# One hybrid transformer layer: spatial gating, rotary attention, convolutional feed-forward

A Trainium2 kernel in Tile, and a series of changes to it. Each change is traced through the code, then its result is given.

The kernel splits each fp32 operand into a high and a low float32r part, and `mm3` forms a product from three matmuls that accumulate in PSUM. The input projection runs as 28 block products in a loop over `n`, with `in_add` and `in_prep` preparing operands several products ahead and `in_evac` combining the banks into `u` and `zb`. `z_step` normalises `zb` block by block into `znh` and `znl`, which `gmlp` multiplies with `wsh` and `wsl`; `wo_low` projects the gated result, and value, key, query, attention and feed-forward stages follow. SBUF tiles come from tags with fixed slot counts, among them 24 for `pg`, 12 for `w`, 3 for `L` and 2 for `raw`. The code runs under `tc.manual_schedule()`, so each engine takes its instructions as written, and Tile adds the waits between engines and for slots.

## The inputs

The reference program's inputs, by name, type and shape:

~~~text
x: float32 [1, 1024, 1024]
p: float32 [1, 1, 1024, 256]
positions: int32 [1, 1024]
w_in: float32 [1, 1024, 2560]
ln_z_g: float32 [1, 512]
ln_z_b: float32 [1, 512]
w_s: float32 [1, 8, 128, 128]
b_s: float32 [1, 8, 128]
w_o: float32 [1, 1024, 1024]
ln1_g: float32 [1, 1024]
ln1_b: float32 [1, 1024]
w_ff_a: float32 [1, 1024, 2816]
w_ff_b: float32 [1, 1024, 2816]
conv_w: float32 [1, 3, 2816]
conv_b: float32 [1, 2816]
w_ff_down: float32 [1, 2816, 1024]
ln2_g: float32 [1, 1024]
ln2_b: float32 [1, 1024]
w_ple_gate: float32 [1, 1024, 1024]
b_ple_gate: float32 [1, 1024]
w_ple_in: float32 [1, 256, 1024]
ln3_g: float32 [1, 1024]
ln3_b: float32 [1, 1024]
~~~

## The kernel

This version passes the check below. Parts that the changes do not touch are left out, as marked.

~~~python
import collections
import math
from contextlib import ExitStack
import concourse.bass as bass
import concourse.tile as tile
from concourse import mybir
from concourse._compat import with_exitstack
import concourse._compat as _compat
def _warn_once_fixed(msg, *args, **kwargs):
    kwargs.pop("level", None)
    pass
_compat.warn_once_per_call_stack = _warn_once_fixed
_compat.log.warn_once_per_call_stack = _warn_once_fixed
try:
    import concourse.bass as _b
    _b.log.warn_once_per_call_stack = _warn_once_fixed
except Exception:
    pass
F32 = mybir.dt.float32
F32R = mybir.dt.float32r
I32 = mybir.dt.int32
AF = mybir.ActivationFunctionType
OP = mybir.AluOpType
PSUM = bass.MemoryType.PSUM
DRAM = bass.MemoryType.DRAM
S = 1024
DM = 1024
NT = S // 128
KB = DM // 128
H = 8
DH = 64
DFF = 2816
NF = DFF // 128
NG = NF // 2
DPLE = 256
ALPHA = 2.0 ** 0.25
EPS = 1e-5
NEG = -1e30
INV_FREQ = [1.0, 0.1939227432012558, 0.03760603070259094, 0.007292664609849453,
            0.0014142135623842478, 0.00027424818836152554, 5.3182957344688475e-05,
            1.0313385246263351e-05]
MAGIC = 12582912.0
TWO_PI = (6.28125, 0.0019350051879882812, 3.0199159819567e-07)
PI_CLAMP = 3.1415925
@with_exitstack
def hybrid_layer(ctx, tc, x, xT, pT, pos, w_in, ln_z_g, ln_z_b, w_sT, b_sT, w_o,
# ... lines 47 to 49 left out
    PE, ACT, DVE, POOL, SP = nc.tensor, nc.scalar, nc.vector, nc.gpsimd, nc.sync
    ctx.enter_context(tc.manual_schedule())
    consts = ctx.enter_context(tc.tile_pool(name="consts", bufs=1))
    pool = ctx.enter_context(tc.tile_pool(name="pool", bufs=1))
    small = ctx.enter_context(tc.tile_pool(name="small", bufs=2))
    dram = ctx.enter_context(tc.tile_pool(name="dram", bufs=1, space=DRAM))
    def big(shape, dt, name):
        return pool.tile(shape, dt, name=name, tag="L", bufs=3)
    def page(shape, dt, name):
        return pool.tile(shape, dt, name=name, tag="pg", bufs=24)
    def wpage(shape, dt, name):
        return pool.tile(shape, dt, name=name, tag="w", bufs=12)
    def rawpage(shape):
        return pool.tile(shape, F32, name="raw", tag="raw", bufs=2)
    psR = ctx.enter_context(tc.tile_pool(name="psR", bufs=1, space=PSUM, side="right"))
    psL, n_t, n_d = [], [0], [0]
    def psum_left(name):
        close_psum()
        cm = tc.tile_pool(name=name, bufs=2, space=PSUM)
        psL.extend([cm.__enter__(), cm])
    def close_psum():
        if psL:
            psL[1].__exit__(None, None, None)
            psL.clear()
    def ps1(tag):
        if tag == "T":
            tag = ("D1", "B", "B")[n_t[0] % 3]
            n_t[0] += 1
        if tag == "P":
            return psL[0].tile([128, 512], F32, name=tag, tag=tag, bufs=4)
        if tag in ("S", "O"):
            return psL[0].tile([128, 512], F32, name=tag, tag=tag, bufs=2)
        return psR.tile([128, 512], F32, name=tag, tag=tag, bufs=2 if tag == "B" else 1)
    def psA(name):
        return psL[0].tile([128, 1024], F32, name=name, tag="A", bufs=2)
    def psB(name):
        return ps1("B")
    def psD(name):
        n_d[0] += 1
        return ps1(f"D{(n_d[0] + 1) % 2}")
    def copy(eng, dst, src):
        if eng is ACT:
            ACT.activation(dst, src, AF.Copy)
        else:
            eng.tensor_copy(dst, src)
    def split(hi, lo, src, hi_eng=ACT, lo_eng=DVE):
        copy(hi_eng, hi, src)
        lo_eng.tensor_tensor(lo, src, hi.bitcast(F32), OP.subtract)
    def load_w(src, shape, name, hi_eng=ACT, lo_eng=POOL, parts=1, alloc=wpage):
        raw = rawpage(shape)
        hi = alloc(shape, F32R, name + "h")
        lo = alloc(shape, F32R, name + "l")
        n = shape[1] // parts
        for q in range(parts):
            SP.dma_start(raw[:, q * n:(q + 1) * n], src[:, q * n:(q + 1) * n])
        for q in range(parts):
            sl = slice(q * n, (q + 1) * n)
            split(hi[:, sl], lo[:, sl], raw[:, sl], hi_eng, lo_eng)
        return hi, lo
    def mm3(ps, sh, sl, mh, ml, first, last):
        PE.matmul(ps, sh, mh, start=first, stop=False)
        PE.matmul(ps, sh, ml, start=False, stop=False)
        PE.matmul(ps, sl, mh, start=False, stop=last)
    def bcast(dst, vec, n, eng=SP):
        eng.dma_start(dst, bass.AP(tensor=vec.tensor, offset=vec.offset, ap=[[0, 128], [1, n]]))
        return dst
    ctx.callback(close_psum)
    psum_left("psA1")
    ident = consts.tile([128, 128], F32, name="ident")
    mask = consts.tile([128, S], F32, name="mask")
    posi = consts.tile([128, NT], I32, name="posi")
    inv = consts.tile([128, 8], F32, name="inv")
    bs = consts.tile([128, H], F32, name="bs")
    cw = consts.tile([128, NF, 4], F32, name="cw")
    warm = wpage([128, 512], mybir.dt.bfloat16, "warm")
    DVE.memset(warm, 0.0)
    neghalf = consts.tile([128, 1], F32, name="neghalf")
    POOL.memset(neghalf, -0.5)
    negone = consts.tile([128, 2], F32, name="negone")
    POOL.memset(negone, -1.0)
    cos_t = consts.tile([128, NT, 8], F32, name="cos_t")
    sin_t = consts.tile([128, NT, 8], F32, name="sin_t")
    def ln_stats(src, n, eps=EPS):
        nch = n // 512
        st = small.tile([128, 2, 6], F32, name="st", bufs=2)
        for c in range(nch):
            DVE.bn_stats(st[:, c, :], src[:, c * 512:(c + 1) * 512])
        return ln_rs(st[:, 0:nch, :], eps)
    def ln_rs(st, eps):
        mv = small.tile([128, 2], F32, name="mv", bufs=3)
        DVE.bn_aggr(mv, st)
        rs = small.tile([128, 1], F32, name="rs", bufs=3)
        POOL.tensor_scalar(rs, mv[:, 1:2], eps, None, op0=OP.add)
        POOL.tensor_tensor(rs, rs, neghalf, OP.pow)
        return mv, rs
    def ln_dve(dst, src, mv, rs, g_bc, b_bc):
        DVE.scalar_tensor_tensor(dst, src, mv[:, 0:1], g_bc, op0=OP.subtract, op1=OP.mult)
        DVE.scalar_tensor_tensor(dst, dst, rs[:, 0:1], b_bc, op0=OP.mult, op1=OP.add)
    def ln_act_pool(dst, src, mv, rs, g_bc, b_bc):
        nb = small.tile([128, 1], F32, name="nb", bufs=2)
        DVE.scalar_tensor_tensor(nb, mv[:, 0:1], -1.0, rs, op0=OP.mult, op1=OP.mult)
        ACT.activation(dst, src, AF.Identity, bias=nb[:, 0:1], scale=rs[:, 0:1])
        POOL.tensor_tensor(dst, dst, g_bc, OP.mult)
        POOL.tensor_tensor(dst, dst, b_bc, OP.add)
    x1acc_d = dram.tile([NT, 128, DM], F32, name="x1acc_d")
    x1_d = dram.tile([NT, 128, DM], F32, name="x1_d")
    hid_d = dram.tile([NG, 128, 7, 512], F32, name="hid_d")
    xr, xh, xl, wr = {}, {}, {}, {}
    def load_x(kh, th, k):
        kk, c = divmod(k, 2)
        if c == 0:
            xr[kh, th, kk] = page([128, 2, 512], F32, "xr")
        SP.dma_start(xr[kh, th, kk][:, c, :], xT[kh, th, :, k, :])
    def load_win(g, kh, k):
        kk, c = divmod(k, 2)
        if c == 0:
            wr[g, kh, kk] = wpage([128, 2, 512], F32, "wr")
        SP.dma_start(wr[g, kh, kk][:, c, :], w_in[g, 2 * kh + kk, :, c, :])
    def blk4(d, a, b, k):
        return d[a, b, k // 2][:, k % 2, :]
    def split_x(kh, tp):
        h = xh[kh, tp] = page([128, 4, 256], F32R, "xh")
        l = xl[kh, tp] = page([128, 4, 256], F32R, "xl")
        for kk in range(2):
            src = xr[kh, tp // 2, kk][:, :, (tp % 2) * 256:(tp % 2 + 1) * 256]
            split(h[:, 2 * kk:2 * kk + 2], l[:, 2 * kk:2 * kk + 2], src, ACT, POOL)
    def xs(a, k, i):
        return a[k // 4, i // 2][:, k % 4, (i % 2) * 128:(i % 2 + 1) * 128]
    class Loader:
        def __init__(self, srcs, shape, name, lo_eng=POOL):
            self.srcs, self.shape, self.name, self.lo_eng = srcs, shape, name, lo_eng
            self.done = []
        def load(self, n=1):
            for _ in range(n):
                self.done.append(load_w(self.srcs[len(self.done)], self.shape, self.name, lo_eng=self.lo_eng))
        def __getitem__(self, k):
            return self.done[k]
    def group(g, lo_eng=DVE):
        return Loader([w_in[g, s] for s in range(4)], [128, 2, 512], "wi", lo_eng)
    for k in range(4):
        load_win(3, 0, k)
        load_x(0, 0, k)
    for k in range(4):
        load_win(3, 1, k)
        load_x(1, 0, k)
    for k in range(4):
        load_x(0, 1, k)
        load_x(1, 1, k)
        load_win(4, 0, k)
    for k in range(4):
        load_win(4, 1, k)
    gbz = page([128, 2, 512], F32, "gbz")
    bcast(gbz[:, 0, :], ln_z_g, 512)
    bcast(gbz[:, 1, :], ln_z_b, 512)
    SP.dma_start(ident, c_id)
    SP.dma_start(bs, b_sT)
    SP.dma_start(posi, pos)
    bcast(inv, c_inv, 8)
    SP.dma_start(cw, conv)
    SP.dma_start(mask, c_mask)
    wsr = rawpage([128, H, 128])
    SP.dma_start(wsr, w_sT)
    u = big([128, NT, 512], F32, "u")
    znh = big([128, NT, 512], F32R, "znh")
    znl = big([128, NT, 512], F32R, "znl")
    zb = [page([128, 2, 512], F32, "z") for _ in range(4)]
    ch, s3 = [], []
    aop, bop = {}, {}
    def in_quads(k):
        return ([blk4(xr, kh, th, k) for th, kh in ((0, 0), (0, 1), (1, 0), (1, 1))]
                + [blk4(wr, g, kh, k) for kh, g in ((0, 3), (0, 4), (1, 3), (1, 4))])
    def in_add(n):
        if n >= 28:
            return
        p, k = divmod(n, 4)
        a11, a12, a21, a22, b11, b12, b21, b22 = in_quads(k)
        if p == 2 and k % 2 == 0:
            ch.append(page([128, 2, 512], F32, "ch"))
        if p == 4 and k % 2 == 0:
            s3.append(rawpage([128, 2, 512]))
        c = ch[k // 2][:, k % 2, :] if p >= 2 else None
        if p == 2:
            POOL.tensor_tensor(c, a21, a22, OP.add)
            DVE.tensor_tensor(b11, b12, b11, OP.subtract)
        elif p == 3:
            POOL.tensor_tensor(c, c, a11, OP.subtract)
            DVE.tensor_tensor(b11, b22, b11, OP.subtract)
        elif p == 4:
            POOL.tensor_tensor(s3[k // 2][:, k % 2, :], a11, a21, OP.subtract)
            DVE.tensor_tensor(b12, b22, b12, OP.subtract)
        elif p == 5:
            POOL.tensor_tensor(b21, b21, b11, OP.subtract)
        elif p == 6:
            POOL.tensor_tensor(c, a12, c, OP.subtract)
    def in_prep(n):
        if n >= 28:
            return
        p, k = divmod(n, 4)
        a11, a12, a21, a22, b11, b12, b21, b22 = in_quads(k)
        c = ch[k // 2][:, k % 2, :] if p >= 2 else None
        d = s3[k // 2][:, k % 2, :] if p == 4 else None
        A = aop[n] = page([128, 2, 512], F32R, "aop")
        B = bop[n] = (wpage if n % 5 < 2 else page)([128, 2, 512], F32R, "bop")
        split(A[:, 0], A[:, 1], (a11, a12, c, c, d, a22, c)[p])
        split(B[:, 0], B[:, 1], (b11, b21, b11, b11, b12, b21, b22)[p], ACT, DVE if p < 2 else POOL)
    banks = {}
    def in_evac(p, t):
        b = banks[p][t]
        z0, z1, u0, u1 = zb[t // 2][:, t % 2, :], zb[2 + t // 2][:, t % 2, :], u[:, t, :], u[:, 4 + t, :]
        if p == 0:
            copy(ACT, z0, b)
        for q, dst, src in ((1, u0, z0), (2, z1, z0), (3, u1, z0), (3, z0, z1), (4, z1, z0), (4, u1, u1),
                            (5, u1, u1), (6, z0, z0)):
            if p == q:
                DVE.tensor_tensor(dst, src, b, OP.add)
        for q, dst in ((1, u0), (4, z1), (5, u1), (6, z0)):
            if p == q:
                ACT.activation(dst, dst, AF.Gelu)
        if p in (4, 6):
            z_new.append(t if p == 6 else 4 + t)
    z_new, z_prev = [], []
    def z_step():
        if z_prev:
            i, zz, stats = z_prev.pop()
            ln_dve(zz, zz, *stats, gbz[:, 0, :], gbz[:, 1, :])
            split(znh[:, i, :], znl[:, i, :], zz)
        if z_new:
            i = z_new.pop(0)
            zz = zb[i // 2][:, i % 2, :]
            z_prev.append((i, zz, ln_stats(zz, 512)))
    wt = psA("zA")
    for _ in range(10):
        PE.matmul(wt[:, 0:512], warm[:, 0:128], warm, start=True, stop=True)
    for n in range(4):
        in_prep(n)
    WOL = Loader([w_o[4 + k] for k in range(4)], [128, 1024], "wol", POOL)
    for n in range(28):
        p, k = divmod(n, 4)
        if k == 0:
            if p % 2 == 0:
                pa = [psA("zA"), psA("zA")]
                banks[p] = [pa[t // 2][:, (t % 2) * 512:(t % 2 + 1) * 512] for t in range(4)]
            else:
                banks[p] = [psB("zB"), psB("zB"), psD("zD"), psD("zD")]
        A, B = aop.pop(n), bop.pop(n)
        for t in range(4):
            ts = slice(t * 128, (t + 1) * 128)
            mm3(banks[p][t], A[:, 0, ts], A[:, 1, ts], B[:, 0], B[:, 1], k == 0, k == 3)
        if p:
            in_evac(p - 1, k)
        in_add(n + 5)
        in_prep(n + 4)
        if n == 8:
            POOL.affine_select(wsr, wsr, pattern=[[0, H], [1, 128]], compare_op=OP.is_ge, fill=0.0,
                               base=0, channel_multiplier=-1)
            wsh = wpage([128, H, 128], F32R, "wsh")
            wsl = wpage([128, H, 128], F32R, "wsl")
            split(wsh, wsl, wsr)
        if n > 20:
            z_step()
    for t in range(4):
        in_evac(6, t)
    z_step()
    def dense_pair(j, W, pa):
        for k in range(KB):
            mh = W[k // 2][0][:, k % 2, :]
            ml = W[k // 2][1][:, k % 2, :]
            for t in range(2):
                i = 2 * j + t
                mm3(pa[:, t * 512:(t + 1) * 512], xs(xh, k, i), xs(xl, k, i), mh, ml, k == 0, k == KB - 1)
            yield
    def run(gen):
        for _ in gen:
            pass
    def gmlp(ch):
        for g in range(H):
            ps = (psB if g % 2 else psD)("gps")[:, 0:256]
            psv = ps.rearrange("p (c d) -> p c d", c=4)
            cs, gs = slice(4 * ch, 4 * ch + 4), slice(g * 64, (g + 1) * 64)
            mm3(psv, wsh[:, g, :], wsl[:, g, :], znh[:, cs, gs], znl[:, cs, gs], True, True)
            uv = u[:, cs, gs]
            DVE.scalar_tensor_tensor(uv, psv, bs[:, g:g + 1], uv, op0=OP.add, op1=OP.mult)
            yield
    gms = {}
    def gm_T(i):
        gt = psB("gt")
        for k in range(4):
            PE.transpose(gt[:, k * 128:(k + 1) * 128], u[:, i, k * 128:(k + 1) * 128], ident)
        gm = page([128, 2, 512], F32R, "gm")
        split(gm[:, 0, :], gm[:, 1, :], gt)
        gms[i] = gm
    def wo_mm(ps, a, hf, WO):
        cs = slice(hf * 512, (hf + 1) * 512)
        for k in range(4):
            mm3(ps, a(0, k), a(1, k), WO[k][0][:, cs], WO[k][1][:, cs], k == 0, k == 3)
    Wv = group(2)
    Wv.load(1)
    xrs = {}
    def wo_low(i):
        gm = gms.pop(i)
        xr = page([128, DM], F32, "xres")
        ACT.dma_start(xr, x[i * 128:(i + 1) * 128, :])
        for hf in range(2):
            ps = psD("wops")
            wo_mm(ps, lambda hl, k: gm[:, hl, k * 128:(k + 1) * 128], hf, WOL)
            xsl = xr[:, hf * 512:(hf + 1) * 512]
            DVE.scalar_tensor_tensor(xsl, xsl, ALPHA, ps, op0=OP.mult, op1=OP.add)
        for q in list(xrs):
            ACT.dma_start(x1acc_d[q], xrs.pop(q))
        xrs[i] = xr
    run(gmlp(1))
    WOL.load(4)
    gm_T(4)
    gm_T(5)
    wo_order = [4, 5, 6, 7, 0, 1, 2, 3]
    for n, i in enumerate(wo_order):
        if n == 3:
            run(gmlp(0))
            gm_T(0)
            gm_T(1)
        wo_low(i)
        if n < 2 or 3 < n < 6:
            gm_T(wo_order[n + 2])
        if n < 2:
            z_step()
            z_step()
        if n == 4:
            Wv.load(1)
        split_x(n % 2, n // 2)
    Wv.load(2)
    for q in list(xrs):
        ACT.dma_start(x1acc_d[q], xrs.pop(q))
    rp = page([128, 3, NT, 8], F32, "rp")
    posf, ang, nn = rp[:, 0, 0, :], rp[:, 1], rp[:, 2]
    DVE.tensor_copy(posf, posi)
    DVE.tensor_tensor(ang, posf[:, :, None].to_broadcast([128, NT, 8]),
                      inv[:, None, :].to_broadcast([128, NT, 8]), OP.mult)
    for sc in (1024.0, 1.0):
        DVE.tensor_scalar(nn, ang, 1.0 / (2.0 * math.pi * sc), MAGIC, op0=OP.mult, op1=OP.add)
        DVE.tensor_scalar(nn, nn, -MAGIC, None, op0=OP.add)
        for cc in TWO_PI:
            DVE.scalar_tensor_tensor(ang, nn, -cc * sc, ang, op0=OP.mult, op1=OP.add)
    DVE.tensor_scalar(ang, ang, PI_CLAMP, -PI_CLAMP, op0=OP.min, op1=OP.max)
    ACT.activation(sin_t, ang, AF.Sin)
    DVE.tensor_scalar(nn, ang, -1.0, None, op0=OP.mult)
    DVE.tensor_tensor(nn, nn, ang, OP.max)
    DVE.tensor_scalar(nn, nn, -1.0, math.pi / 2, op0=OP.mult, op1=OP.add)
    ACT.activation(cos_t, nn, AF.Sin)
    KE = big([128, 4, S], F32R, "KE")
    KO = big([128, 4, S], F32R, "KO")
    VL = big([128, 4, H, 128], F32R, "VL")
    VP = {}
    def vs(kb):
        if kb < 4:
            return VL[:, kb]
        if kb not in VP:
            VP[kb] = page([128, H, 128], F32R, "VP")
        return VP[kb]
    W = Wv
    Wk = group(1)
    for j in range(4):
        pa = psA("vps")
        run(dense_pair(j, W, pa))
        if j == 1:
            Wk.load(2)
        if j == 3:
            Wk.load(2)
        for t in range(2):
            v = vs(2 * j + t)
            split(v[:, :, 0:64], v[:, :, 64:128], pa[:, t * 512:(t + 1) * 512].rearrange("p (h d) -> p h d", h=H))
    def rope(tok, j):
        tv = tok.rearrange("p a (h d) -> p a h d", h=H)
        cb = cos_t[:, 2 * j:2 * j + 2, None, :].to_broadcast([128, 2, H, 8])
        sb = sin_t[:, 2 * j:2 * j + 2, None, :].to_broadcast([128, 2, H, 8])
        r = page([128, 4, 2, H, 8], F32, "rt")
        x1 = tv[:, :, :, 0:8]
# ... lines 426 to 432 left out
    def tok_T(tok, t, tag="B"):
        kt = ps1(tag)
        for k in range(4):
            PE.transpose(kt[:, k * 128:(k + 1) * 128], tok[:, t, k * 128:(k + 1) * 128], ident)
        return kt.rearrange("p (a b) -> p a b", a=4)
    def k_post(j, tok, t):
        kt = tok_T(tok, t)
        ts = slice((2 * j + t) * 128, (2 * j + t + 1) * 128)
        copy(ACT, KE[0:64, :, ts], kt[0:64])
        copy(ACT, KO[64:128, :, ts], kt[64:128])
        DVE.tensor_tensor(KE[64:128, :, ts], kt[0:64], KE[0:64, :, ts].bitcast(F32), OP.subtract)
        DVE.tensor_tensor(KO[0:64, :, ts], kt[64:128], KO[64:128, :, ts].bitcast(F32), OP.subtract)
    QE, QO, QL = {}, {}, {}
    def q_post(j, t):
# ... lines 447 to 453 left out
        ts = slice(t * 128, (t + 1) * 128)
        copy(ACT, qe[0:64, :, ts], kt[0:64])
        copy(ACT, qo[64:128, :, ts], kt[64:128])
        copy(ACT, qo[0:64, :, ts], kt[64:128])
        def rest():
            copy(DVE, qe[64:128, :, ts], kt[0:64])
            DVE.tensor_tensor(ql[0:64, :, ts], kt[0:64], qe[0:64, :, ts].bitcast(F32), OP.subtract)
            DVE.tensor_tensor(ql[64:128, :, ts], kt[64:128], qo[64:128, :, ts].bitcast(F32), OP.subtract)
        return rest
    W = Wk
    Wq = group(0)
    post = None
    for j in range(4):
        pa = psA("kps")
        g = dense_pair(j, W, pa)
        if post is not None:
            for t in range(2):
                for _ in range(5 - 3 * t):
# ... lines 472 to 474 left out
        if j == 1:
            Wq.load(2)
        if j == 3:
            Wq.load(2)
        tok = page([128, 2, 512], F32, "tok")
        ACT.activation(tok.rearrange("p a b -> p (a b)"), pa, AF.Copy)
        rope(tok, j)
        post = (j, tok)
    W = Wq
    q_toks = {}
    def q_dense(j):
        tok = page([128, 2, 512], F32, "tok")
        for t in range(2):
            ps = ps1("O") if j == 1 and t == 1 else ps1("D0")
            i = 2 * j + t
            for k in range(KB):
                mm3(ps, xs(xh, k, i), xs(xl, k, i), W[k // 2][0][:, k % 2, :], W[k // 2][1][:, k % 2, :],
                    k == 0, k == KB - 1)
                if k % 2 == 1 and k < KB - 1:
# ... lines 494 to 509 left out
    WOU = []
    def load_wou():
        for k in range(4):
            raw = rawpage([128, DM])
            hi = wpage([128, DM], F32R, "wouh")
            lo = wpage([128, DM], F32R, "woul")
            WOU.append((hi, lo))
            SP.dma_start(raw, w_o[k])
            if k:
                yield
            for hf in range(2):
                cs = slice(hf * 512, (hf + 1) * 512)
                copy(ACT, hi[:, cs], raw[:, cs])
                yield
                POOL.tensor_tensor(lo[:, cs], raw[:, cs], hi[:, cs].bitcast(F32), OP.subtract)
            if k == 0:
                yield
# ... lines 527 to 542 left out
    def unit_out(I, h):
        st = unit_state.pop((I, h))
        o = st["o"]
        p, odd = divmod(h, 2)
        if h == 0:
            mixes[I] = wpage([128, 4, 256], F32, "mixf")
        r, r2 = (slice(64, 128), slice(0, 64)) if odd else (slice(0, 64), slice(64, 128))
        ot = small.tile([128, 256], F32, name="ot", bufs=1)
        copy(ACT, ot[r], o[r2, 0:256])
        mix = mixes[I][r, p, :]
        later.append(lambda: DVE.tensor_tensor(mix, o[r, 0:256], ot[r], OP.add))
    x1 = {}
    lnp = []
    def ln1_gen(i, quick):
        xr = x1[i]
        st = small.tile([128, 2, 6], F32, name="st", bufs=2)
        for c in range(2):
            DVE.bn_stats(st[:, c, :], xr[:, c * 512:(c + 1) * 512])
            if not quick:
                yield
        mv = small.tile([128, 2], F32, name="mv", bufs=3)
        DVE.bn_aggr(mv, st)
        rs = small.tile([128, 1], F32, name="rs", bufs=3)
        POOL.tensor_scalar(rs, mv[:, 1:2], EPS, None, op0=OP.add)
        POOL.tensor_tensor(rs, rs, neghalf, OP.pow)
        if quick:
            ln_dve(xr, xr, mv, rs, *lnp)
            SP.dma_start(x1_d[i], xr)
            return
        yield
        nb = small.tile([128, 1], F32, name="nb", bufs=2)
# ... lines 574 to 576 left out
        yield
        ACT.activation(xr, xr, AF.Identity, bias=nb[:, 0:1], scale=rs[:, 0:1])
        yield
        for par, op in ((lnp[0], OP.mult), (lnp[1], OP.add)):
            for hf in range(2):
                cs = slice(hf * 512, (hf + 1) * 512)
                POOL.tensor_tensor(xr[:, cs], xr[:, cs], par[:, cs], op)
                yield
                yield
        SP.dma_start(x1_d[i], xr)
    sides = []
    def advance():
        for g in list(sides):
            if next(g, "end") == "end":
                sides.remove(g)
    mix_hl = {}
    def mix_pages():
        return wpage([128, 4, 256], F32R, "mixh"), wpage([128, 4, 256], F32R, "mixl")
    def early_mix(I):
        mh, ml = mix_hl[I] = mix_pages()
        mf = mixes[I]
        copy(ACT, mh[:, 0:3], mf[:, 0:3])
        later.append(lambda: DVE.tensor_tensor(ml[:, 0:3], mf[:, 0:3], mh[:, 0:3].bitcast(F32), OP.subtract))
    def wo_up(I):
        if not lnp:
            lnp.append(bcast(page([128, DM], F32, "g1"), ln1_g, DM))
            lnp.append(bcast(page([128, DM], F32, "b1"), ln1_b, DM))
        mf = mixes.pop(I)
        mh, ml = mix_hl.pop(I, None) or mix_pages()
        for t in range(2):
            xr = x1[2 * I + t] = page([128, DM], F32, "x1")
            SP.dma_start(xr, x1acc_d[2 * I + t])
        for ps in ((slice(3, 4),) if I == 3 else (slice(0, 2), slice(2, 4))):
            copy(ACT, mh[:, ps], mf[:, ps])
            yield "stop"
            DVE.tensor_tensor(ml[:, ps], mf[:, ps], mh[:, ps].bitcast(F32), OP.subtract)
        if I < 3:
            yield "stop"
        for t in range(2):
            xr = x1[2 * I + t]
            ts = slice(t * 128, (t + 1) * 128)
            for hf in range(2):
                cs = slice(hf * 512, (hf + 1) * 512)
                ps = ps1("D1" if I == 3 and hf else "D0")
                for k in range(4):
                    mm3(ps, mh[:, k, ts], ml[:, k, ts], WOU[k][0][:, cs], WOU[k][1][:, cs], k == 0, k == 3)
                    if k < 3:
                        yield
                DVE.tensor_tensor(xr[:, cs], xr[:, cs], ps, OP.add)
                yield "stop"
            sides.append(ln1_gen(2 * I + t, I == 3))
    def s_chunks(I):
        out = []
        for part in range(2):
            n = (2 * I + part + 1) * 128
            out += [(part, c0, min(512, n - c0), c0 + 512 >= n) for c0 in range(0, n, 512)]
        return out
    def unit_S(I, h, chunk):
        part, c0, w_, last = chunk
        st = unit_state.setdefault((I, h), {})
        n = (2 * I + part + 1) * 128
        p, odd = divmod(h, 2)
        ts = slice(part * 128, (part + 1) * 128)
        q_hi = (QO if odd else QE)[I][:, p, ts]
        K = KO if odd else KE
        r = slice(64, 128) if odd else slice(0, 64)
        q_lo = QL[I][r, p, ts]
        if part == 0 and c0 == 0:
            st["den"] = small.tile([128, 2], F32, name="den", bufs=5)
            st["nmx"] = small.tile([128, 4], F32, name="nmx", bufs=5)
# ... lines 647 to 668 left out
        def ttr():
            DVE.tensor_tensor_reduce(dst, o, mask[:, m0:m0 + w_], op0=OP.add, op1=OP.min,
                                     accum_out=acc, scale=-1.0, scalar=prev)
        return ttr
    def unit_exp(I, h, part):
        st = unit_state[I, h]
        ACT.activation(st[part], st[part], AF.Exp, bias=st["m", part], scale=-1.0,
                       accum_out=st["den"][:, part:part + 1])
    def unit_norm(I, h):
        st = unit_state[I, h]
        rd = small.tile([128, 2], F32, name="rd", bufs=4)
        POOL.tensor_tensor(rd, st["den"], negone, OP.pow)
        for part in range(2):
            POOL.tensor_scalar(st[part], st[part], rd[:, part:part + 1], 1.0, op0=OP.mult, op1=OP.mult)
    def unit_T(I, h, m):
        st = unit_state[I, h]
        pp = ps1("T")
        blocks = [(0, 2 * m), (1, 2 * m)] + ([(0, 2 * m + 1)] if m < I else []) + [(1, 2 * m + 1)]
        for n, (part, kb) in enumerate(blocks):
            PE.transpose(pp[:, n * 128:(n + 1) * 128], st[part][:, kb * 128:(kb + 1) * 128], ident)
        w_ = len(blocks) * 128
        pt = page([128, 2, 512], F32R, "pt")
        copy(ACT, pt[:, 0, 0:w_], pp[:, 0:w_])
        later.append(lambda: DVE.tensor_tensor(pt[:, 1, 0:w_], pp[:, 0:w_], pt[:, 0, 0:w_].bitcast(F32),
                                               OP.subtract))
        return pt
# ... lines 695 to 699 left out
    def pump(k):
        for _ in range(k):
            while queue:
                r = next(queue[0], "end")
                if r != "end":
                    break
                queue.pop(0)
            if queue and r == "stop":
                return
    def attention(plan):
# ... lines 710 to 713 left out
        def flush(keep):
            while len(pending) > keep:
                a = pending.pop(0)
                unit_PV(*a)
                if a[2] == a[0]:
                    outs.append(a[:2])
        for n in range(-3, len(units)):
            if n in plan:
                plan[n]()
            news = []
            v = s_ptr
            if v < len(units) and v - n <= 3 and sum(pages_of[max(n, 0):v + 1]) <= 6:
                news = [(v, ch) for ch in s_chunks(units[v][0])]
                s_ptr += 1
            banks = units[n][0] + 1 if n >= 0 else 1
            for m in range(banks):
                take = -(-len(news) // (banks - m))
                ttrs = [unit_S(*units[v], ch) for v, ch in news[:take]]
                for f in ttrs + later:
                    f()
                later.clear()
                for d in [d for d in due if d[0] <= slot]:
                    due.remove(d)
                    d[2]()
                for v, ch in news[:take]:
                    if ch[3]:
                        due.append((slot + 1, "e", lambda v=v, p=ch[0]: unit_exp(*units[v], p)))
                        if ch[0] == 1:
                            due.append((slot + 2, "n", lambda v=v: unit_norm(*units[v])))
                news = news[take:]
                if n >= 0:
# ... lines 745 to 748 left out
                if posts and slot >= posts[0][0] and posts[0][1] in q_toks:
                    later.append(q_post(*posts.pop(0)[1:]))
                pump(rate[0])
                for o in outs:
# ... lines 753 to 766 left out
    class XOp:
        def __init__(self, alloc):
            self.hl = alloc()
        def dst(self, hl, j):
            cs = slice(j * 128, (j + 1) * 128)
            if len(self.hl) == 1:
                return [(self.hl[0][:, hl, :, cs], slice(0, 4))]
            return [(self.hl[2 * hl + c][:, :, cs], slice(2 * c, 2 * c + 2)) for c in range(2)]
        def mov(self, hl, k):
            if len(self.hl) == 1:
                return self.hl[0][:, hl, k, :]
            return self.hl[2 * hl + k // 2][:, k % 2, :]
    def op_big():
        return [big([128, 2, 4, 512], F32R, "xop")]
    def op_pages(alloc):
        return lambda: [alloc([128, 2, 512], F32R, "xop") for _ in range(4)]
    op_alloc = {"B11": op_big, "B21": op_big, "T2": op_big, "B22": op_pages(wpage),
                "T3": op_pages(page), "T1": op_pages(page), "T4": op_pages(page)}
    xops, tc12, tc34 = {}, {}, {}
    def t_pair(eng, j):
        e, o = x1[2 * j], x1[2 * j + 1]
        t = tc12[j] = page([128, DM], F32, "tc12")
        eng.tensor_tensor(t[:, 0:512], o[:, 0:512], e[:, 0:512], OP.subtract)
        eng.tensor_tensor(t[:, 512:1024], o[:, 512:1024], t[:, 0:512], OP.subtract)
    def t_pair2(eng, j):
        o = x1[2 * j + 1]
        t = tc34[j] = page([128, DM], F32, "tc34")
        eng.tensor_tensor(t[:, 0:512], o[:, 512:1024], o[:, 0:512], OP.subtract)
    def t_pair3(eng, j):
        e, t = x1[2 * j], tc34[j]
        eng.tensor_tensor(t[:, 512:1024], e[:, 512:1024], tc12[j][:, 512:1024], OP.subtract)
    def op_src(op, j):
        if op == "B11":
            return x1[2 * j][:, 0:512]
        if op == "B21":
            return x1[2 * j][:, 512:1024]
        if op == "B22":
            return x1[2 * j + 1][:, 512:1024]
        t = tc12 if op in ("T1", "T2") else tc34
        return t[j][:, 0:512] if op in ("T1", "T3") else t[j][:, 512:1024]
    def op_T(op, j, tag="B", defer=False):
# ... lines 808 to 814 left out
        his, los = xops[op].dst(0, j), xops[op].dst(1, j)
        for hi, sl in his:
            copy(ACT, hi, pv[:, sl])
        def sub():
            for (hi, sl), (lo, _) in zip(his, los):
                DVE.tensor_tensor(lo, pv[:, sl], hi.bitcast(F32), OP.subtract)
        if defer:
            later.append(sub)
        else:
            sub()
    def xt_gen():
        for j in range(2):
            for op in ("B11", "B21"):
                op_T(op, j, tag="S", defer=True)
                yield "stop"
# ... lines 830 to 845 left out
    def at_12():
        pump(20)
        sides.append(wou)
    def at_17():
        while next(wou, "end") != "end":
            pass
        rate[0] = 2
        queue.append(wo_up(0))
    def at_20():
        queue.append(wo_up(1))
    def at_25():
        rate[0] = 1
        queue.append(wo_up(2))
    attention({12: at_12, 17: at_17, 20: at_20, 25: at_25,
               30: lambda: queue.append(xt_gen()), 31: lambda: early_mix(3)})
    pump(100)
    raws = {}
    def load_raw(w, g, e):
        src = w_a if w == 0 else w_b
        r = rawpage([128, DM]) if e == 0 else wpage([128, DM], F32, "wraw")
        SP.dma_start(r, src[2 * g + e])
        raws[w, e] = r
    SEQ = ("A11", "A12", "S2", "S3", "A22", "S1", "S4")
    XOPS = ("B11", "B21", "T2", "T3", "T4", "T1", "B22")
    wops, s24 = {}, {}
    LO, HI = slice(0, 512), slice(512, 1024)
    def prep_s(w, eng):
        r0, r1 = raws[w, 0], raws[w, 1]
        t = s24[w] = page([128, DM], F32, "s24")
        eng.tensor_tensor(r0[:, LO], r0[:, LO], r1[:, LO], OP.subtract)
        eng.tensor_tensor(t[:, LO], r1[:, HI], r0[:, LO], OP.subtract)
    def prep(q, alloc=None, eng=POOL):
        if q >= NG * 14:
            return
        g, r = divmod(q, 14)
        p, w = divmod(r, 2)
        op = SEQ[p]
        alloc = alloc or wpage
        r0, r1 = raws[w, 0], raws.get((w, 1))
        if op == "S2":
# ... lines 886 to 892 left out
        t = alloc([128, 2, 4, 128], F32R, "wop")
        split(t[:, 0].rearrange("p a b -> p (a b)"), t[:, 1].rearrange("p a b -> p (a b)"), src[0][:, src[1]],
              ACT, eng)
        wops[q] = t
# ... lines 897 to 901 left out
    def eo(t, e):
        return t.rearrange("p (j e c) -> p e j c", e=2, c=128)[:, e]
    def blk(t):
        return t.rearrange("p (j c) -> p j c", c=128)
    def product(q, cs=slice(0, 512)):
        g, r = divmod(q, 14)
        p, w = divmod(r, 2)
        tag = ("P", "P") if p % 2 == 0 else (("D0", "D1") if g == 0 or p == 3 else ("B", "B"))
        if cs.start == 0:
            banks[p, w] = ps1(tag[w])
        bank = banks[p, w]
        t, x = wops[q], xops[XOPS[p]]
        if cs.stop == 512:
            del wops[q]
        for k in range(4):
            mm3(bank[:, cs], t[:, 0, k, :], t[:, 1, k, :], x.mov(0, k)[:, cs], x.mov(1, k)[:, cs], k == 0, k == 3)
    def evac(q):
        g, r = divmod(q, 14)
        p, w = divmod(r, 2)
        if p == 1:
            return
# ... lines 923 to 926 left out
        c0, c1 = ctile[g, w, 0], ctile.get((g, w, 1))
        bank = blk(banks.pop((p, w)))
        if p == 0:
            copy(ACT, eo(c0, 0), bank)
# ... lines 931 to 942 left out
    def conv1(g, e):
        f = 2 * g + e
        c = ctile.pop((g, 0, e))
        t = tt[g, e] = page([128, S], F32, "ht")
        ACT.activation(t, c, AF.Identity, bias=cw[:, f, 3:4], scale=cw[:, f, 2:3])
        DVE.scalar_tensor_tensor(t[:, 1:S], c[:, 0:S - 1], cw[:, f, 1:2], t[:, 1:S], op0=OP.mult, op1=OP.add)
        DVE.scalar_tensor_tensor(t[:, 2:S], c[:, 0:S - 2], cw[:, f, 0:1], t[:, 2:S], op0=OP.mult, op1=OP.add)
    def conv2(g, e):
        ACT.activation(tt[g, e], tt[g, e], AF.Gelu)
    def conv3(g, e):
        POOL.tensor_tensor(tt[g, e], tt[g, e], ctile[g, 1, e], OP.mult)
# ... lines 954 to 966 left out
    HIDX = {"A11": 0, "A12": 1, "A22": 2, "S3": 3, "S2": 4, "S4": 5, "S1": 6}
# ... lines 968 to 1000 left out
    DSEQ = ("A11", "A12", "S2", "S4", "S3", "S1", "A22")
    wd0, wd1 = [], []
    aops, bops, araw = {}, {}, {}
    def load_wd0(q):
        wd0.append(big([128, 4, DM], F32, "wd0"))
        for g in range(4 * q, min(4 * q + 4, NG)):
            SP.dma_start(wd0[q][:, g % 4, :], w_down[2 * g])
    def load_wd1(n):
        for g in range(len(wd1), min(len(wd1) + n, NG)):
            wd1.append(page([128, DM], F32, "wd1"))
            SP.dma_start(wd1[g], w_down[2 * g + 1])
    def load_x1(n):
        for i in order[len(x1r):len(x1r) + n]:
            x1r.append(i)
            x1[i] = page([128, DM], F32, "x1r")
            SP.dma_start(x1[i], x1_d[i])
# ... lines 1017 to 1019 left out
    def fetch():
        if not starts:
            return
        p, g = starts.pop(0)
        m = min(2, NG - g)
        r = rawpage([128, 2, 512])
        SP.dma_start(r[:, 0:m, :], hid_d[g:g + m].rearrange("g p o n -> p g o n")[:, :, HIDX[DSEQ[p]], :])
        for c in range(m):
            araw[p * NG + g + c] = r
    def prep_down(n):
# ... lines 1030 to 1033 left out
        A = aops[n] = wpage([128, 2, 512], F32R, "aop")
# ... lines 1035 to 1051 left out
        B = bops[n] = wpage([128, 2, 512], F32R, "bop")
# ... lines 1053 to 1059 left out
    LOOK = 5
# ... lines 1061 to 1085 left out
    DEST = [[(0, 0), (0, 1), (1, 1), (1, 0)], [(0, 0)], [(0, 1), (1, 1), (1, 0)], [(0, 1)], [(1, 1), (1, 0)],
# ... lines 1087 to 1089 left out
    def evac_down(e, hf, j, bank):
        d = x1[2 * j + e][:, HI if hf else LO]
        if (e, hf, j) in touched:
            DVE.tensor_tensor(d, d, bank, OP.add)
        else:
            touched.add((e, hf, j))
            DVE.scalar_tensor_tensor(d, d, ALPHA, bank, op0=OP.mult, op1=OP.add)
    def drain(k):
        for _ in range(min(k, len(evq))):
            evac_down(*evq.pop(0))
    def down_product(p, hook=None):
        tags = ("B", "B", "D0", "D1") if p in (1, 3, 5) else ("P",) * 4
        bank = [ps1(t) for t in tags]
        for g in range(NG):
            n = p * NG + g
            A, B = aops.pop(n), bops.pop(n)
# ... lines 1106 to 1126 left out
    def load_gate(k):
        graw[k] = page([128, DM], F32, "graw")
        SP.dma_start(graw[k], w_gate[k])
    def split_gate(k):
        if wgh[k // 4] is None:
            wgh[k // 4] = big([128, 4, DM], F32R, "wgh")
        if k == 0:
            wgl0.append(big([128, 4, DM], F32R, "wgl0"))
        hi = wgh[k // 4][:, k % 4, :]
        lo = wgl0[0][:, k, :] if k < 4 else wpage([128, DM], F32R, "wgl")
        split(hi, lo, graw.pop(k), ACT, DVE if k % 2 else POOL)
        wg[k] = (hi, lo)
    plraw, pl = [], []
    def load_ple(k):
        plraw.append(page([128, DM], F32, "plraw"))
        SP.dma_start(plraw[-1], w_ple[k] if k < 2 else pT[k - 2])
    def split_ple():
        hi, lo = page([128, DM], F32R, "plh"), page([128, DM], F32R, "pll")
        split(hi, lo, plraw.pop(0), ACT, POOL)
        pl.append((hi, lo))
# ... lines 1147 to 1166 left out
    def gate(i, nxt, mid):
# ... lines 1168 to 1172 left out
        st = small.tile([128, 3, 6], F32, name="st3", bufs=1)
# ... lines 1174 to 1206 left out
    def ln2(i):
        mv, rs = ln_stats(x1[i], DM)
        return lambda: ln_dve(x1[i], x1[i], mv, rs, g2, b2)
    rests = []
    def hook5(g):
        for k, a, b in ((4, 1, 3), (5, 2, 4), (6, 3, 5), (7, 4, 6), (0, 6, 8), (1, 7, 9), (2, 8, 10), (3, 9, 11)):
            if g == a:
                load_gate(k)
            if g == b:
                split_gate(k)
# ... lines 1217 to 1242 left out
def kernel(**inputs):
# ... lines 1244 to 1284 left out
    for name, v in lay.items():
        v = np.ascontiguousarray(v)
        arrays[f"in_{name}_dram"] = v
        args[name] = nc.dram_tensor(f"in_{name}_dram", v.shape, mybir.dt.from_np(v.dtype),
                                    kind="ExternalInput").ap()
    args["out"] = nc.dram_tensor("out_0_dram", (S, DM), F32, kind="ExternalOutput").ap()
# ... lines 1291 to 1295 left out
~~~

## The check

Each version is built for the chip and then run in the instruction-level simulator with its race detector on. The run must end, and the outputs must be finite and agree with the reference within bounds. A version can fail by a data race (a PSUM bank conflict among them), a semaphore race, a deadlock, NaN or inf, wrong values, a read of memory that it has not written, or a refusal by the build. The simulator fills memory that was never written with NaN and refuses most reads of bytes that still belong to an earlier tile. Tile gives a tile its slot at its first write; tiles of one tag take their slots in the order in which the code first writes them, while other ready work may be reordered; a deadlock over slots is found when the kernel is built.

## Change 1, to the kernel above

~~~diff
--- before.py
+++ after.py
@@ -222,12 +222,14 @@
         if n >= 28:
             return
         p, k = divmod(n, 4)
-        a11, a12, a21, a22, b11, b12, b21, b22 = in_quads(k)
+        a11, a12, a21, a22 = (blk4(xr, kh, th, k) for th, kh in ((0, 0), (0, 1), (1, 0), (1, 1)))
+        b11, b12, b21, b22 = (blk4(wr, g, kh, k) for kh, g in ((0, 3), (0, 4), (1, 3), (1, 4)))
         if p == 2 and k % 2 == 0:
             ch.append(page([128, 2, 512], F32, "ch"))
         if p == 4 and k % 2 == 0:
             s3.append(rawpage([128, 2, 512]))
         c = ch[k // 2][:, k % 2, :] if p >= 2 else None
+        d = s3[k // 2][:, k % 2, :] if p == 4 else None
         if p == 2:
             POOL.tensor_tensor(c, a21, a22, OP.add)
             DVE.tensor_tensor(b11, b12, b11, OP.subtract)
@@ -267,22 +269,32 @@
                 ACT.activation(dst, dst, AF.Gelu)
         if p in (4, 6):
             z_new.append(t if p == 6 else 4 + t)
-    z_new, z_prev = [], []
+    z_new, z_mid, z_lo = [], [], []
     def z_step():
-        if z_prev:
-            i, zz, stats = z_prev.pop()
+        if z_lo:
+            z_lo.pop(0)()
+        if z_mid:
+            i, zz, stats = z_mid.pop(0)
             ln_dve(zz, zz, *stats, gbz[:, 0, :], gbz[:, 1, :])
-            split(znh[:, i, :], znl[:, i, :], zz)
+            copy(ACT, znh[:, i, :], zz)
+            z_lo.append(lambda: DVE.tensor_tensor(znl[:, i, :], zz, znh[:, i, :].bitcast(F32), OP.subtract))
         if z_new:
-            i = z_new.pop(0)
-            zz = zb[i // 2][:, i % 2, :]
-            z_prev.append((i, zz, ln_stats(zz, 512)))
+            j = z_new.pop(0)
+            zj = zb[j // 2][:, j % 2, :]
+            z_mid.append((j, zj, ln_stats(zj, 512)))
     wt = psA("zA")
     for _ in range(10):
         PE.matmul(wt[:, 0:512], warm[:, 0:128], warm, start=True, stop=True)
     for n in range(4):
         in_prep(n)
-    WOL = Loader([w_o[4 + k] for k in range(4)], [128, 1024], "wol", POOL)
+    WOL, wol_raw = [], []
+    def load_wol():
+        wol_raw.append(rawpage([128, DM]))
+        SP.dma_start(wol_raw[-1], w_o[4 + len(WOL) + len(wol_raw) - 1])
+    def split_wol():
+        hi, lo = wpage([128, DM], F32R, "wolh"), wpage([128, DM], F32R, "woll")
+        split(hi, lo, wol_raw.pop(0), ACT, POOL)
+        WOL.append((hi, lo))
     for n in range(28):
         p, k = divmod(n, 4)
         if k == 0:
@@ -307,9 +319,10 @@
             split(wsh, wsl, wsr)
         if n > 20:
             z_step()
-    for t in range(4):
-        in_evac(6, t)
-    z_step()
+        if n in (20, 21, 24, 26):
+            load_wol()
+        if n in (23, 25, 26, 27):
+            split_wol()
     def dense_pair(j, W, pa):
         for k in range(KB):
             mh = W[k // 2][0][:, k % 2, :]
@@ -357,9 +370,12 @@
         for q in list(xrs):
             ACT.dma_start(x1acc_d[q], xrs.pop(q))
         xrs[i] = xr
+    z_step()
+    z_step()
     run(gmlp(1))
-    WOL.load(4)
     gm_T(4)
+    for t in range(4):
+        in_evac(6, t)
     gm_T(5)
     wo_order = [4, 5, 6, 7, 0, 1, 2, 3]
     for n, i in enumerate(wo_order):
@@ -370,7 +386,7 @@
         wo_low(i)
         if n < 2 or 3 < n < 6:
             gm_T(wo_order[n + 2])
-        if n < 2:
+        if n < 3:
             z_step()
             z_step()
         if n == 4:
~~~

The change makes `z_step` a three-stage pipeline, replaces the `WOL` loader with `load_wol` and `split_wol` calls inside the loop, and moves `in_evac(6, t)` after `gm_T(4)`. Two things are to be checked: whether every `znh` and `znl` block is written before the `gmlp` call that reads it, and whether the `raw` and `w` slots free in time for each `w_o` block in order.

`in_evac(4, k)` queues blocks 4 to 7 at `n` = 20 to 23, and `z_step` runs at 21 to 27. Block 4 gets statistics at 21, `znh` at 22 and its deferred `znl` at 23; block 7 gets them at 24, 25 and 26, before `gmlp(1)`. `in_evac(6, t)` then queues blocks 0 to 3, and six calls follow at `n` = 0, 1 and 2. Block 3 has statistics in the fourth, `znh` in the fifth and `znl` in the sixth. `gmlp(0)` opens `n == 3`, so every block is written first. The lambda keeps its `i` and `zz`, because the new block is bound to `j` and `zj`.

The two `raw` slots last held `s3`, read up to `n` = 15. Loads at 20, 21, 24 and 26 index `w_o[4]` to `w_o[7]`; the splits at 23 and 25 free the slots for 24 and 26. In `w` at 23, `wsh`, `wsl`, `bop[25]` and `bop[26]` remain, since `in_prep(27)` has just made the last read of `b22`. Eight slots are left for four high and low pairs.

Verdict: it passes the check.

Result: the version passed the check.

## Change 2, on top of change 1

This one passes the check and is taken as given; a later change starts from it.

~~~diff
--- before.py
+++ after.py
@@ -222,14 +222,12 @@
         if n >= 28:
             return
         p, k = divmod(n, 4)
-        a11, a12, a21, a22 = (blk4(xr, kh, th, k) for th, kh in ((0, 0), (0, 1), (1, 0), (1, 1)))
-        b11, b12, b21, b22 = (blk4(wr, g, kh, k) for kh, g in ((0, 3), (0, 4), (1, 3), (1, 4)))
+        a11, a12, a21, a22, b11, b12, b21, b22 = in_quads(k)
         if p == 2 and k % 2 == 0:
             ch.append(page([128, 2, 512], F32, "ch"))
         if p == 4 and k % 2 == 0:
             s3.append(rawpage([128, 2, 512]))
         c = ch[k // 2][:, k % 2, :] if p >= 2 else None
-        d = s3[k // 2][:, k % 2, :] if p == 4 else None
         if p == 2:
             POOL.tensor_tensor(c, a21, a22, OP.add)
             DVE.tensor_tensor(b11, b12, b11, OP.subtract)
~~~

## Change 3, on top of change 2

~~~diff
--- before.py
+++ after.py
@@ -249,7 +249,7 @@
         c = ch[k // 2][:, k % 2, :] if p >= 2 else None
         d = s3[k // 2][:, k % 2, :] if p == 4 else None
         A = aop[n] = page([128, 2, 512], F32R, "aop")
-        B = bop[n] = (wpage if n % 5 < 2 else page)([128, 2, 512], F32R, "bop")
+        B = bop[n] = page([128, 2, 512], F32R, "bop")
         split(A[:, 0], A[:, 1], (a11, a12, c, c, d, a22, c)[p])
         split(B[:, 0], B[:, 1], (b11, b21, b11, b11, b12, b21, b22)[p], ACT, DVE if p < 2 else POOL)
     banks = {}
~~~

The change allocates every `bop` tile from `page`, where some came from `wpage`. Two things are to be checked: whether the 24 `pg` slots hold `xr`, `gbz`, `zb`, `ch` and all `aop` and `bop` tiles live at once, and whether any slot that `in_prep(n + 4)` waits for is released by work that does not itself wait on that call.

`xr` has eight `page` tiles, all kept because `split_x` reads them after the loop. `gbz` adds one, `zb` four and `ch` two, which makes 15 once `zb[3]` is first written at `n` = 14. When `in_prep(n + 4)` is reached, the operands of `n + 1` to `n + 3` hold six more and those of product `n` two: 23 of 24. The new `A` takes the free slot, and `B` needs one that product `n` gives back. Live together without product `n`, the tiles are 15 + 8 = 23, so they fit.

The slots of `aop[n]` and `bop[n]` are released by the twelve matmuls of product `n`, four `mm3` calls of three. Those stand above `in_prep(n + 4)` in the same iteration. They read what `in_prep(n)` wrote four calls earlier. From `p` = 2 on, their banks come from tags that were last held by `banks[p - 2]`, which `in_evac` emptied throughout the preceding block of four products. Nothing they wait for is issued by `in_prep(n + 4)`, so its wait always ends.

Verdict: it passes the check.

Result: the version passed the check.

## Change 4, to the kernel above

This one passes the check and is taken as given; later changes start from it.

~~~diff
--- before.py
+++ after.py
@@ -228,6 +228,7 @@
         if p == 4 and k % 2 == 0:
             s3.append(rawpage([128, 2, 512]))
         c = ch[k // 2][:, k % 2, :] if p >= 2 else None
+        d = s3[k // 2][:, k % 2, :] if p == 4 else None
         if p == 2:
             POOL.tensor_tensor(c, a21, a22, OP.add)
             DVE.tensor_tensor(b11, b12, b11, OP.subtract)
@@ -235,7 +236,7 @@
             POOL.tensor_tensor(c, c, a11, OP.subtract)
             DVE.tensor_tensor(b11, b22, b11, OP.subtract)
         elif p == 4:
-            POOL.tensor_tensor(s3[k // 2][:, k % 2, :], a11, a21, OP.subtract)
+            POOL.tensor_tensor(d, a11, a21, OP.subtract)
             DVE.tensor_tensor(b12, b22, b12, OP.subtract)
         elif p == 5:
             POOL.tensor_tensor(b21, b21, b11, OP.subtract)
~~~

## Change 5, on top of change 4

~~~diff
--- before.py
+++ after.py
@@ -167,14 +167,13 @@
         SP.dma_start(wr[g, kh, kk][:, c, :], w_in[g, 2 * kh + kk, :, c, :])
     def blk4(d, a, b, k):
         return d[a, b, k // 2][:, k % 2, :]
-    def split_x(kh, tp):
-        h = xh[kh, tp] = page([128, 4, 256], F32R, "xh")
-        l = xl[kh, tp] = page([128, 4, 256], F32R, "xl")
-        for kk in range(2):
-            src = xr[kh, tp // 2, kk][:, :, (tp % 2) * 256:(tp % 2 + 1) * 256]
-            split(h[:, 2 * kk:2 * kk + 2], l[:, 2 * kk:2 * kk + 2], src, ACT, POOL)
+    def split_x(kh, th, kk):
+        raw = xr[kh, th, kk]
+        h = xh[kh, th, kk] = page([128, 2, 512], F32R, "xh")
+        xl[kh, th, kk] = raw.bitcast(F32R)
+        split(h, xl[kh, th, kk], raw, ACT, POOL)
     def xs(a, k, i):
-        return a[k // 4, i // 2][:, k % 4, (i % 2) * 128:(i % 2 + 1) * 128]
+        return a[k // 4, i // 4, (k % 4) // 2][:, k % 2, (i % 4) * 128:(i % 4 + 1) * 128]
     class Loader:
         def __init__(self, srcs, shape, name, lo_eng=POOL):
             self.srcs, self.shape, self.name, self.lo_eng = srcs, shape, name, lo_eng
@@ -210,19 +209,16 @@
     wsr = rawpage([128, H, 128])
     SP.dma_start(wsr, w_sT)
     u = big([128, NT, 512], F32, "u")
-    znh = big([128, NT, 512], F32R, "znh")
-    znl = big([128, NT, 512], F32R, "znl")
-    zb = [page([128, 2, 512], F32, "z") for _ in range(4)]
+    zb = big([128, NT, 512], F32, "zb")
+    znl = zb.bitcast(F32R)
     ch, s3 = [], []
     aop, bop = {}, {}
-    def in_quads(k):
-        return ([blk4(xr, kh, th, k) for th, kh in ((0, 0), (0, 1), (1, 0), (1, 1))]
-                + [blk4(wr, g, kh, k) for kh, g in ((0, 3), (0, 4), (1, 3), (1, 4))])
-    def in_add(n):
+    def in_prep(n):
         if n >= 28:
             return
         p, k = divmod(n, 4)
-        a11, a12, a21, a22, b11, b12, b21, b22 = in_quads(k)
+        a11, a12, a21, a22 = (blk4(xr, kh, th, k) for th, kh in ((0, 0), (0, 1), (1, 0), (1, 1)))
+        b11, b12, b21, b22 = (blk4(wr, g, kh, k) for kh, g in ((0, 3), (0, 4), (1, 3), (1, 4)))
         if p == 2 and k % 2 == 0:
             ch.append(page([128, 2, 512], F32, "ch"))
         if p == 4 and k % 2 == 0:
@@ -242,21 +238,14 @@
             POOL.tensor_tensor(b21, b21, b11, OP.subtract)
         elif p == 6:
             POOL.tensor_tensor(c, a12, c, OP.subtract)
-    def in_prep(n):
-        if n >= 28:
-            return
-        p, k = divmod(n, 4)
-        a11, a12, a21, a22, b11, b12, b21, b22 = in_quads(k)
-        c = ch[k // 2][:, k % 2, :] if p >= 2 else None
-        d = s3[k // 2][:, k % 2, :] if p == 4 else None
         A = aop[n] = page([128, 2, 512], F32R, "aop")
-        B = bop[n] = (wpage if n % 5 < 2 else page)([128, 2, 512], F32R, "bop")
+        B = bop[n] = page([128, 2, 512], F32R, "bop")
         split(A[:, 0], A[:, 1], (a11, a12, c, c, d, a22, c)[p])
         split(B[:, 0], B[:, 1], (b11, b21, b11, b11, b12, b21, b22)[p], ACT, DVE if p < 2 else POOL)
     banks = {}
     def in_evac(p, t):
         b = banks[p][t]
-        z0, z1, u0, u1 = zb[t // 2][:, t % 2, :], zb[2 + t // 2][:, t % 2, :], u[:, t, :], u[:, 4 + t, :]
+        z0, z1, u0, u1 = zb[:, t, :], zb[:, 4 + t, :], u[:, t, :], u[:, 4 + t, :]
         if p == 0:
             copy(ACT, z0, b)
         for q, dst, src in ((1, u0, z0), (2, z1, z0), (3, u1, z0), (3, z0, z1), (4, z1, z0), (4, u1, u1),
@@ -271,13 +260,12 @@
     z_new, z_prev = [], []
     def z_step():
         if z_prev:
-            i, zz, stats = z_prev.pop()
-            ln_dve(zz, zz, *stats, gbz[:, 0, :], gbz[:, 1, :])
-            split(znh[:, i, :], znl[:, i, :], zz)
+            i, stats = z_prev.pop()
+            ln_dve(zb[:, i, :], zb[:, i, :], *stats, gbz[:, 0, :], gbz[:, 1, :])
+            split(znh[:, i, :], znl[:, i, :], zb[:, i, :])
         if z_new:
             i = z_new.pop(0)
-            zz = zb[i // 2][:, i % 2, :]
-            z_prev.append((i, zz, ln_stats(zz, 512)))
+            z_prev.append((i, ln_stats(zb[:, i, :], 512)))
     wt = psA("zA")
     for _ in range(10):
         PE.matmul(wt[:, 0:512], warm[:, 0:128], warm, start=True, stop=True)
@@ -298,7 +286,6 @@
             mm3(banks[p][t], A[:, 0, ts], A[:, 1, ts], B[:, 0], B[:, 1], k == 0, k == 3)
         if p:
             in_evac(p - 1, k)
-        in_add(n + 5)
         in_prep(n + 4)
         if n == 8:
             POOL.affine_select(wsr, wsr, pattern=[[0, H], [1, 128]], compare_op=OP.is_ge, fill=0.0,
@@ -306,6 +293,8 @@
             wsh = wpage([128, H, 128], F32R, "wsh")
             wsl = wpage([128, H, 128], F32R, "wsl")
             split(wsh, wsl, wsr)
+        if n == 20:
+            znh = big([128, NT, 512], F32R, "znh")
         if n > 20:
             z_step()
     for t in range(4):
@@ -374,9 +363,9 @@
         if n < 2:
             z_step()
             z_step()
-        if n == 4:
+        if n == 2:
             Wv.load(1)
-        split_x(n % 2, n // 2)
+        split_x(n // 2 % 2, n // 4, n % 2)
     Wv.load(2)
     for q in list(xrs):
         ACT.dma_start(x1acc_d[q], xrs.pop(q))
~~~

The change puts the low parts `xl` and `znl` over `xr` and `zb`, merges `in_add` into `in_prep`, allocates `bop` from `page`, and issues the second `Wv.load(1)` at `n == 2`. Two things are to be checked: whether that load can get `w` slots with `wsh` and `wsl` still needed by `gmlp(0)`, and whether each in-place subtract follows every other read of its raw data.

After the input loop, the first `Wv.load(1)` takes two `w` slots and `WOL.load(4)` eight; `wsh` and `wsl` hold the other two, making 12. `WOL` is read until the last `wo_low`, and the first `Wv` pair until `dense_pair`. The load at `n == 2` therefore needs slots whose first release comes from `gmlp(0)`, at `n == 3`.

In that load, the ScalarE copy into the high tile waits for a slot, and the VectorE low subtract waits for the copy. Under `tc.manual_schedule()` VectorE takes its instructions as written, so the `scalar_tensor_tensor` of group `g` = 0 stays behind that subtract. Group 0 sits in `D0`, which has one buffer; group 2 takes `D1` and group 4 wants `D0` again. TensorE stops there, groups 4 to 7 have not read `wsh` and `wsl`, and neither slot is freed. The circle is closed.

The in-place subtracts come after the last `in_prep` reads of `xr` and after the statistics and normalisation of `zb`. They are ordered, but the slot circle blocks the build.

Verdict: it deadlocks.

Result: the version deadlocked.

~~~text
DeadlockException: Deadlock detected!
Tile raw_1326 (needed by I-1329, InstDMACopy from kernel.py::104) is waiting for a slot of tag 'raw' (without tag= or offset=, a tile's tag is its name) of pool 'pool' (bufs=2); all of that tag's slots are held by raw_1069, raw_1320.
Tile wih_1070 (needed by I-1073, InstActivation from kernel.py::92) is waiting for a slot of tag 'w' of pool 'pool' (bufs=12); all of that tag's slots are held by wih_833, wil_834, wolh_879, wolh_885, wolh_891, wolh_897, woll_880, woll_886, woll_892, woll_898, wsh_376, wsl_377.
Tile D0_1098 (needed by I-1099, InstMatmult from kernel.py::110) is waiting for a slot of tag 'D0' (without tag= or offset=, a tile's tag is its name) of pool 'psR' (bufs=1); all of that tag's slots are held by D0_1078.
[cut]
~~~
